# A change to a kernel

A Trainium2 kernel in Tile for eight cores. Each change is traced through the code before it is run; then its result is given, and at the end why.

## The inputs

From the reference program:

~~~python
D_MODEL = 1024
BATCH = 1
SEQ = 1024
DEPTH = 2
GRID_W = 64
CTX_LEN = 256
EPS = 1e-6
Q_BLOCK = 128
ROPE_THETA = 10000.0
F32 = jnp.float32
POOL_WINDOWS = (2, 4, 8, 16)
POOL_GROUP = D_MODEL // 8
POOL_WIDTH = POOL_GROUP * len(POOL_WINDOWS)
DIFF_HEADS = 4
DIFF_HEAD_DIM = 64
DIFF_V_DIM = 2 * DIFF_HEAD_DIM
DIFF_QK_WIDTH = DIFF_HEADS * 2 * DIFF_HEAD_DIM
DIFF_WIDTH = DIFF_HEADS * DIFF_V_DIM
AB_IN_WIDTH = POOL_WIDTH + 2 * DIFF_QK_WIDTH + DIFF_WIDTH
AB_OUT_WIDTH = POOL_WIDTH + DIFF_WIDTH
MLA_HEADS = 16
MLA_NOPE = 64
MLA_ROPE = 32
MLA_QK = MLA_NOPE + MLA_ROPE
MLA_V = 64
MLA_Q_RANK = 384
MLA_KV_RANK = 256
FFN_HIDDEN = -(-(8 * D_MODEL) // (3 * 256)) * 256
N_AB = (DEPTH + 1) // 2
N_MLA = DEPTH // 2
kernel_name = "hybrid_pool_diffattn_mla_prefix_dit"
~~~

The reference program's inputs, by name, type and shape, before any split over the cores:

~~~text
x: bfloat16 [1, 1024, 1024]
c: bfloat16 [1, 1024]
ctx: bfloat16 [1, 256, 1024]
c_ctx: bfloat16 [1024]
mod_w: bfloat16 [2, 1024, 6144]
mod_b: bfloat16 [2, 6144]
norm_mix_g: bfloat16 [2, 1024]
norm_ffn_g: bfloat16 [2, 1024]
ffn_w_gate: bfloat16 [2, 1024, 2816]
ffn_w_up: bfloat16 [2, 1024, 2816]
ffn_w_down: bfloat16 [2, 2816, 1024]
ab_w_in: bfloat16 [1, 1024, 2048]
ab_w_out: bfloat16 [1, 1024, 1024]
pool_w: bfloat16 [1, 4, 128, 128]
pool_scale: bfloat16 [1, 512]
diff_q_norm_g: bfloat16 [1, 64]
diff_k_norm_g: bfloat16 [1, 64]
diff_lam_q1: bfloat16 [1, 64]
diff_lam_k1: bfloat16 [1, 64]
diff_lam_q2: bfloat16 [1, 64]
diff_lam_k2: bfloat16 [1, 64]
diff_subln_g: bfloat16 [1, 128]
mla_w_dq: bfloat16 [1, 1024, 384]
mla_q_lat_g: bfloat16 [1, 384]
mla_w_uq: bfloat16 [1, 384, 1536]
mla_w_dkv: bfloat16 [1, 1024, 288]
mla_kv_lat_g: bfloat16 [1, 256]
mla_w_ukv: bfloat16 [1, 256, 2048]
mla_q_norm_g: bfloat16 [1, 96]
mla_k_norm_g: bfloat16 [1, 96]
mla_w_out: bfloat16 [1, 1024, 1024]
~~~

## The kernel

This version passes the check below. Parts that the changes do not touch are left out, as marked.

~~~python
import numpy as np
import concourse.bass as bass
from concourse import mybir
F32 = mybir.dt.float32
BF = mybir.dt.bfloat16
F16 = mybir.dt.float16
FR = mybir.dt.float32r
AF = mybir.ActivationFunctionType
OP = mybir.AluOpType
AX = mybir.AxisListType
ET = mybir.EngineType
DEBUG = False
DBGN = []
P = 128
EPS = 1e-6
GROUPS = [list(range(8))]
KB = 1024
def input_shard_spec():
    return {}
def _rope_tables(n_freq):
    f = (10000.0 ** (-np.arange(n_freq, dtype=np.float32) / np.float32(n_freq))).astype(np.float32)
    t = np.arange(1024)
    ang = np.concatenate([(t // 64).astype(np.float32)[:, None] * f, (t % 64).astype(np.float32)[:, None] * f], -1)
    n = 2 * n_freq
    out = np.zeros((P, 2, 10, n), np.float32)
    out[:, 0, :2] = 1.0
    out[:, 0, 2:] = np.cos(ang).reshape(8, P, n).transpose(1, 0, 2)
    out[:, 1, 2:] = np.sin(ang).reshape(8, P, n).transpose(1, 0, 2)
    return out
# ... lines 30 to 33 left out
        def full(n):
            m = np.zeros((n, n), np.float32)
            for t in range(n):
                lo, hi = max(t - w // 2, 0), min(t - w // 2 + w, n)
                m[lo:hi, t] = 1.0 / (hi - lo)
                m[t, t] -= 1.0
            return m
# ... lines 41 to 47 left out
_SZ = {F32: 4, FR: 4, BF: 2, F16: 2}
class Arena:
    def __init__(self, pool, lo, hi):
        self.pool, self.lo, self.hi, self.cur = pool, lo, hi, lo
    def t(self, shape, dt, name, bufs=1):
        n = _SZ[dt]
        for s in shape[1:]:
            n *= s
        n = (n + 31) // 32 * 32
        assert self.cur + n * bufs <= self.hi, (name, self.cur, n * bufs, self.hi)
        off = self.cur
        self.cur += n * bufs
        if bufs == 1:
            return self.pool.tile(shape, dt, name=name, tag=name, offset=off, bufs=1)
        return [self.pool.tile(shape, dt, name=f"{name}_{i}", tag=f"{name}_{i}", offset=off + i * n, bufs=1) for i in range(bufs)]
def kernel(tc, ins, outs):
    nc = tc.nc
    V, A, G, T, SY = nc.vector, nc.scalar, nc.gpsimd, nc.tensor, nc.sync
    out = outs[0]
    def dbg(name, ap):
        if DEBUG:
            d = nc.dram_tensor("dbg_" + name, list(ap.shape), ap.dtype if ap.dtype != FR else F32, kind="Internal")
            G.dma_start(out=d[tuple(slice(None) for _ in ap.shape)], in_=ap if ap.dtype != FR else ap.bitcast(F32))
            DBGN.append("dbg_" + name)
    def bc(ap, axis, n):
        u = ap.unsqueeze(axis)
        s = list(u.shape)
        s[axis] = n
        return u.to_broadcast(s)
    def allgather(pairs):
        with tc.collective(replica_groups=GROUPS, shared_outs=[d for d, _ in pairs], sems=1) as cc:
            (rv,) = cc.sems
            for d, s in pairs:
                cc.remote_dma_broadcast_einops(d, s, remote_sem=rv, repeat="R p f -> S p R f")
            cc.wait_inc(rv, 16 * len(pairs), acquire=[d for d, _ in pairs])
    def alltoall(dst, src):
        with tc.collective(replica_groups=GROUPS, shared_outs=[dst], sems=1) as cc:
            (rv,) = cc.sems
            cc.remote_dma_broadcast_einops(dst, src, remote_sem=rv, rearrange="R p S f -> S p R f")
            cc.wait_inc(rv, 16, acquire=[dst])
    def rsqrt(dst, src, scale, tmp):
        A.activation(tmp, src, AF.Ln, bias=epsc[0:src.shape[0], :], scale=scale)
        A.activation(dst, tmp, AF.Exp, scale=-0.5)
    def dep(a, b, sync=True):
        tc.add_manual_dep(a.ins, b.ins.name, mybir.DependencyInfo(
            mybir.DependencyClass.Sync if sync else mybir.DependencyClass.NoSync, mybir.DependencyReason.DATA), reason="order")
# ... lines 94 to 99 left out
    with ExitStack() as es:
# ... lines 101 to 103 left out
        def bank(i, shape, dt, name):
            return psp.tile(shape, dt, name=name, tag=f"b{i}", bufs=1)
        NRING, NG = 8, 11
        RING0, WD0, LW0, C0, TOP = 0, 64 * KB, 108 * KB, 137 * KB, 196 * KB
        A.preload_act_table_set("natural_log_exp_and_others")
        ident32 = pp.tile([P, P], F32, name="ident32")
        identb = pp.tile([P, P], BF, name="identb")
        ident16 = pp.tile([P, P], F16, name="ident16")
        onesr = pp.tile([P, P], FR, name="onesr")
        epsc = pp.tile([P, 1], F32, name="epsc")
        rowsA = pp.tile([48, P], BF, name="rowsA")
        rowsB = pp.tile([96, P], BF, name="rowsB")
        SY.dma_start(out=rowsA[0:8, :], in_=ins["c"][0].rearrange("(k p) -> k p", p=P))
        A.dma_start(out=ident32[:], in_=eye_d[:, :])
        A.dma_start(out=rowsA[8:16, :], in_=ins["c_ctx"].rearrange("(k p) -> k p", p=P))
        A.dma_start(out=rowsA[16:32, :], in_=ins["norm_mix_g"].rearrange("l (k p) -> (l k) p", p=P))
        A.dma_start(out=rowsA[32:48, :], in_=ins["norm_ffn_g"].rearrange("l (k p) -> (l k) p", p=P))
        A.dma_start(out=rowsB[:, :], in_=ins["mod_b"].rearrange("l (k p) -> (l k) p", p=P))
# ... lines 122 to 125 left out
        vecA = pp.tile([P, 48], F32, name="vecA")
        vecB = pp.tile([P, 96], F32, name="vecB")
        mv = pp.tile([P, 8, 4], F16, name="mv")
        modl = [pp.tile([P, 48, 2], F32, name=f"mod{l}") for l in range(2)]
        G1 = [pp.tile([P, 8, 2], F32, name=f"G1_{l}") for l in range(2)]
        G2 = [pp.tile([P, 8, 2], F32, name=f"G2_{l}") for l in range(2)]
        neglam = pp.tile([P, 1], F32, name="neglam")
        sublng = pp.tile([P, 1], F32, name="sublng")
        hT = pp.tile([P, 8, 160], F32, name="hT")
        sh1 = pp.tile([P, 8, 2], F16, name="sh1")
        shF = [pp.tile([P, 8, 2], F16, name=f"shF{l}") for l in range(2)]
        brow = pp.tile([2, 672], F16, name="brow")
        brT = [pp.tile([2, 2, 512], F16, name="brT")]
        cbt = [pp.tile([P, 4, 2], F16, name=f"cbt{i}") for i in range(2)]
        msk = pp.tile([2, 160], F32, name="msk")
        lg = pp.tile([5, P], BF, name="lg")
        def wslice(w, lo, n):
            return w[:, bass.ds(lo, n)].rearrange("(k p) f -> p k f", p=P)
# ... lines 144 to 201 left out
        PQ = l0.t([P, 10, 320], F32, "PQ")
        qkn = l0.t([P, 10, 2, 65], F32, "qkn")
        UD = l0.t([P, 10, 2, 64], F16, "UD")
        VA = l0.t([P, 10, 129], F16, "VA")
        QT = l0.t([P, 1280], FR, "QT")
        KT = l0.t([P, 1280], FR, "KT")
# ... lines 208 to 217 left out
        def gated(d):
            if gate[0] is not None:
                dep(d, gate[0])
            if chain[0] is not None:
                dep(d, chain[0], False)
            if chain_on[0]:
                chain[0] = d
            return d
        def warm(n, bk, nm, after=None):
            pj = bank(bk, [P, 4, 128], F32, "warm" + nm)
            for i in range(n):
                w_ = T.matmul(pj[:], ident16[:], bc(ident16[:], 1, 4), start=True, stop=True)
                if after is not None and i == 0:
                    dep(w_, after)
        def mod_mms(pm, wm, parts):
            for hf in range(2):
                for q in range(8 * parts):
                    k, hl = q // parts, q % parts
                    T.matmul(pm[:, hf * 2:hf * 2 + 2], wm[:, k, hf * 128:(hf + 1) * 128], mv[:, k, hl * 2:hl * 2 + 2],
                             start=(q == 0), stop=(q == 8 * parts - 1))
        def rope_tab(i, hf):
            sl = slice(hf * 32, hf * 32 + 32)
            so = slice(32 - hf * 32, 64 - hf * 32)
            V.tensor_tensor(tC[:, :, i, sl], rope0[:, 0], bc(growf[:, i, sl], 1, 10), OP.mult)
            G.tensor_tensor(tS[:, :, i, sl], rope0[:, 1], bc((ngrow if hf == 0 else growf)[:, i, so], 1, 10), OP.mult)
        pj_ = {}
        def proj_mm(t, bk, ks):
            if t not in pj_:
                pj_[t] = bank(bk, [P, 512], F32, f"pj{t}")
            for k in ks:
                st_ = aCc[:, k, t * 128:(t + 1) * 128] if t < 2 else aL[k // 4][:, t - 2, k % 4, :]
                T.matmul(pj_[t][:, 0:320], st_, wall[:, k, :], start=(k == 0), stop=(k == 7))
        def proj_ev(t, eng=None):
            if eng is V:
                return V.tensor_copy(PQ[:, t], pj_[t][:, 0:320])
            return A.activation(PQ[:, t], pj_[t][:, 0:320], AF.Copy)
        def rope_a(g, n):
            s = slice(2 * g, 2 * g + 2)
            sq, t1, t2 = sq_[n % 2], t1_[n % 2], t2_[n % 2]
            A.activation(sq[:], PQ[:, s, 0:128], AF.Square)
            src_ = PQ[:, s, 0:128].rearrange("p t (b d) -> p t b d", b=2)
            G.tensor_tensor(t2[:, :, :, 0:32], src_[:, :, :, 32:64], tS[:, s, :, 0:32], OP.mult)
            G.tensor_tensor(t2[:, :, :, 32:64], src_[:, :, :, 0:32], tS[:, s, :, 32:64], OP.mult)
            V.tensor_tensor(t1[:], PQ[:, s, 0:128], tC[:, s].rearrange("p t b d -> p t (b d)"), OP.mult)
            return V.reduce_sum(ssq[:, s], sq[:].rearrange("p t (b d) -> p t b d", b=2), axis=AX.X)
        def rope_b(g, n):
            s = slice(2 * g, 2 * g + 2)
            t1, t2 = t1_[n % 2], t2_[n % 2]
            rsqrt(ssq[:, s], ssq[:, s], 1.0 / 64, lnq[:, s])
            V.tensor_tensor(t1[:], t1[:], t2[:].rearrange("p t b d -> p t (b d)"), OP.add)
            V.tensor_tensor(qkn[:, s, :, 0:64], t1[:].rearrange("p t (b d) -> p t b d", b=2), bc(ssq[:, s], 3, 64), OP.mult)
        def uv(g):
            s = slice(2 * g, 2 * g + 2)
            G.tensor_copy(VA[:, s, 0:128], PQ[:, s, 192:320])
            G.tensor_copy(UD[:, s], bc(PQ[:, s, 128:192], 2, 2))
        def tr_pair(g, n):
            pt = bank(6 + n % 2, [P, 2, 2, 128], F32, f"ptq{g}")
            for b in range(2):
                for i in range(2):
                    T.transpose(out=pt[0:65, b, i, :], in_=qkn[:, 2 * g + i, b, :], identity=ident32[:])
            A.activation(KT[0:65, g * 256:(g + 1) * 256], pt[0:65, 1].rearrange("p a b -> p (a b)"), AF.Copy)
            if n % 2:
                V.tensor_copy(QT[0:65, g * 256:(g + 1) * 256], pt[0:65, 0].rearrange("p a b -> p (a b)"))
            else:
                A.activation(QT[0:65, g * 256:(g + 1) * 256], pt[0:65, 0].rearrange("p a b -> p (a b)"), AF.Copy)
# ... lines 283 to 396 left out
        PT_ = wdA.t([P, 10, 256], F16, "PT", bufs=2)
# ... lines 398 to 411 left out
        def load_gu(l, c, part=None):
            if part == 1:
                gated(SY.dma_start(out=wu_t[l, c][:], in_=ins["ffn_w_up"][l, :, c * 256:(c + 1) * 256].rearrange("(k p) f -> p k f", p=P)))
                return
            o = RING0 + (c % NRING) * 8 * KB
            g_ = big.tile([P, 8, 256], BF, name=f"wg{l}_{c}", tag=f"wg{l}_{c}", offset=o, bufs=1)
            u_ = big.tile([P, 8, 256], BF, name=f"wu{l}_{c}", tag=f"wu{l}_{c}", offset=o + 4 * KB, bufs=1)
            gated(SY.dma_start(out=g_[:], in_=ins["ffn_w_gate"][l, :, c * 256:(c + 1) * 256].rearrange("(k p) f -> p k f", p=P)))
            if part is None:
                gated(SY.dma_start(out=u_[:], in_=ins["ffn_w_up"][l, :, c * 256:(c + 1) * 256].rearrange("(k p) f -> p k f", p=P)))
            wg_t[l, c], wu_t[l, c] = g_, u_
# ... lines 423 to 430 left out
        def l1_latent_loads():
            gated(SY.dma_start(out=wdkv[:], in_=ins["mla_w_dkv"][0].rearrange("(k p) f -> p k f", p=P)))
            gated(SY.dma_start(out=wdq[:], in_=ins["mla_w_dq"][0].rearrange("(k p) f -> p k f", p=P)))
            gated(SY.dma_start(out=wukv[:], in_=wslice(ins["mla_w_ukv"][0], pid * 256, 256)))
            gated(SY.dma_start(out=wuq[:], in_=wslice(ins["mla_w_uq"][0], pid * 192, 192)))
            gated(SY.dma_start(out=lg[0:2, :], in_=ins["mla_kv_lat_g"][0].rearrange("(k p) -> k p", p=P)))
            gated(SY.dma_start(out=lg[2:5, :], in_=ins["mla_q_lat_g"][0].rearrange("(k p) -> k p", p=P)))
# ... lines 438 to 453 left out
        def mod_blocks(bs):
            if bs[0] == 0:
                anch["pm"] = bank(5, [P, 5, 4], F32, "pmx")
            pm = anch["pm"]
            for b in bs:
                mod_mms(pm[:, b], wmx[:, b], 1)
            if bs[-1] == 4:
                anch["pool"] = V.tensor_copy(msx[:].rearrange("p (b f) -> p b f", b=5), pm[:])
# ... lines 462 to 488 left out
        def nk(u):
            return 2 if u == 0 else 10
        def max_pieces(n, after=None):
# ... lines 492 to 498 left out
                    def f(qi=qi, t=t, c=c, nch=nch):
                        w = min(512, w_all - c * 512)
                        sn = bank(sncnt[0] % 3, [P, 512], F32, f"sn{sncnt[0]}")
                        sncnt[0] += 1
                        T.matmul(sn[:, 0:w], QT[:, t * 128:(t + 1) * 128], KT[:, c * 512:c * 512 + w], start=True, stop=True)
                        mxt = mx_[(2 * n + qi) % 3]
                        r_ = V.reduce_max(mxt[:, c:c + 1], sn[:, 0:w], axis=AX.X)
                        if after is not None:
                            dep(r_, after)
                        if c == nch - 1:
                            V.reduce_max(mn_[n % 3][:, qi, 64:65], mxt[:, 0:nch], axis=AX.X, negate=True)
                    out_.append(f)
            return out_
        def max_tr(n):
            u = units[n]
            pm = bank(6, [P, 2, 128], F32, f"pmn{n}")
            for qi in range(2):
                T.transpose(out=pm[0:65, qi, :], in_=mn_[n % 3][:, qi, :], identity=ident32[:])
            A.activation(QT[64:65, u * 256:(u + 1) * 256], pm[64:65].rearrange("p a b -> p (a b)"), AF.Copy)
        def st_group(n, g):
            u = units[n]
            st = bank(3 + stcnt[0] % 2, [P, 2, 256], F32, f"st{stcnt[0]}")
            stcnt[0] += 1
            for j in range(2):
                i = 2 * g + j
                T.matmul(st[:, j, :], KT[:, i * 128:(i + 1) * 128], QT[:, u * 256:(u + 1) * 256], start=True, stop=True)
            return A.activation(PT_[n % 2][:, 2 * g:2 * g + 2, :], st[:], AF.Exp)
# ... lines 526 to 531 left out
                    def f(qi=qi, i=i):
                        T.matmul(po[:, qi, 0:129], PT_[n % 2][:, i, qi * 128:(qi + 1) * 128], VA[:, i, :], start=(i == 0), stop=(i == nk(u) - 1))
                    out_.append(f)
            def fin():
                V.reciprocal(rc_[n % 2][:].unsqueeze(2), po[:, :, 128:129])
                V.tensor_tensor(on_[n % 2][:], po[:, :, 0:128], bc(rc_[n % 2][:], 2, 128), OP.mult)
            def tr():
                pt = bank(6, [P, 2, 128], F16, f"pto{n}")
                for qi in range(2):
                    T.transpose(out=pt[:, qi, :], in_=on_[n % 2][:, qi, :], identity=ident16[:])
                if u == 0:
                    A.activation(osend[:, :, 128:160], pt[:].rearrange("p t (s f) -> p (t s) f", s=4), AF.Copy)
                else:
                    A.activation(osend[:, 2 * u - 2:2 * u, 0:128], pt[:], AF.Copy)
            return out_, fin, tr
        pw_ = {}
        def wo_mm(ms, ks):
            for m in ms:
                if m // 3 not in pw_:
                    pw_[m // 3] = bank((7, 5, 6)[m // 3], [P, 3, 160], F32, f"pwo{m // 3}")
            for k in ks:
                for m in ms:
                    w_ = T.matmul(pw_[m // 3][:, m % 3, :], wo[:, k, m * 128:(m + 1) * 128], mix[:, k, :], start=(k == 0 and m % 3 == 0),
                                  stop=(k == 7), skip_group_check=True)
            return w_
        cbn = [0]
        def row_bias(nm, bks, nv, col, parts, dst, off):
# ... lines 559 to 562 left out
            def mm(i):
                if i == 0:
                    t[0] = bank(bks[0], [P, 4, 2], F32, "c" + nm)
                w_, j, wd_ = tl[i]
                for k in range(8):
                    T.matmul(t[0][0:wd_, i, 0:nv], w_[:, k, j:j + wd_], col[:, k, 0:nv], start=(k == 0), stop=(k == 7))
                if i == n - 1:
                    full = n if wd_ == 128 else n - 1
                    V.tensor_copy(cb_[:, 0:full, 0:nv], t[0][:, 0:full, 0:nv])
                    if full < n:
                        V.tensor_copy(cb_[0:wd_, full, 0:nv], t[0][0:wd_, full, 0:nv])
            def row():
                pr = bank(bks[1], [2, 512], F32, nm)
                for i, (_, _, wd_) in enumerate(tl):
                    T.matmul(pr[0:nv, i * 128:i * 128 + wd_], cb_[0:wd_, i, 0:nv], ident16[0:wd_, 0:wd_], start=True, stop=True)
                m = (n - 1) * 128 + tl[-1][2]
                V.tensor_copy(dst[:, off:off + m], pr[0:nv, 0:m])
            return [lambda i=i: mm(i) for i in range(n)] + [row]
        brF = {0: brT[0], 1: brT[0][0:1]}
        def ffn_bias(l, c, bks):
            return row_bias(f"pfb{l}_{c}", bks, 2 if l == 0 else 1, shF[l], (wg_t[l, c], wu_t[l, c]), brF[l][:, c], 0)
        def spread(ops, n):
            for _ in range(min(n, len(ops))):
                ops.pop(0)()
        def ffn_tiles(l, NT, ar):
            t = {}
            t["fT"] = ar.t([P, 8, NT], F16, f"fT{l}")
            t["hid"] = ar.t([P, 22, NT], F16, f"hid{l}")
            return t
        wd_t = {}
        stt = {}
        def load_wd(l, b):
            w_ = big.tile([P, 22, 256], BF, name=f"wd{l}_{b}", tag=f"wd{l}_{b}", offset=WD0 + b * 11 * KB, bufs=1)
            for q in range(2):
                gated(SY.dma_start(out=w_[:, q * 11:(q + 1) * 11], in_=ins["ffn_w_down"][l, q * 1408:(q + 1) * 1408, b * 256:(b + 1) * 256].rearrange("(k p) f -> p k f", p=P)))
            wd_t[l, b] = w_
        def ffn(l, NT, ar, tt, residual, started, after_gu, pre_block, after_block):
# ... lines 600 to 614 left out
            def gu_banks(c):
                bg, bu = ((1, 3), (2, 4), (5, 6))[c % 3]
                pgu[c] = (bank(bg, [P, 2, NT], F32, f"pg{l}_{c}"), bank(bu, [P, 2, NT], F32, f"pu{l}_{c}"))
            ORD = [0, 3, 6, 1, 4, 7, 2, 5]
            def gu_k(c, k, src, fin):
                for w_, p_ in zip((wg_t[l, c], wu_t[l, c]), pgu[c]):
                    for i in range(2):
                        T.matmul(p_[:, i, :], w_[:, k, i * 128:(i + 1) * 128], src[:, k, :], start=(k == ORD[0] and i == 0), stop=(fin and k == ORD[7]),
                                 skip_group_check=True)
            def first(k):
                if k == ORD[0]:
                    gu_banks(0)
                T.matmul(pss[:, 0:NT], onesr[:], hsq[:, k], start=(k == ORD[0]), stop=(k == ORD[7]))
                gu_k(0, k, hGf, False)
            LAG = 3
            for n, m in enumerate(ORD):
                residual(m)
                A.activation(hsq[:, m], hT[:, m, 0:NT], AF.Square)
                if n % 2:
                    A.activation(hGf[:, m, 0:128], hT[:, m, 0:128], AF.Copy, scale=Gv[:, m, 0:1])
                else:
                    V.tensor_scalar(hGf[:, m, 0:128], hT[:, m, 0:128], Gv[:, m, 0:1], None, op0=OP.mult)
# ... lines 637 to 643 left out
            for k in ORD:
                gu_k(1, k, hGf, False)
            A.activation(ln[:], pss[:, 0:NT], AF.Ln, bias=epsc[:], scale=1.0 / 1024)
            if nv == 2:
# ... lines 648 to 652 left out
            for c in range(2):
                for gi in range(2):
                    for i in range(2):
                        o = gi * 256 + i * 128
                        T.matmul(pgu[c][gi][:, i, :], brF[l][:, c, o:o + 128], st2[:], start=False, stop=True, skip_group_check=True)
            for n, k in enumerate(ORD):
                V.tensor_tensor(hg[:, k], hT[:, k, 0:NT], rs[:], OP.mult)
# ... lines 660 to 668 left out
            for c in range(NG):
# ... lines 670 to 673 left out
                else:
                    gu_banks(c)
                    g_in, u_in = pgu[c]
                    if c == 2:
                        for k in ORD:
                            gu_k(c, k, fT, True)
                    else:
                        for w_, p_ in ((wg_t[l, c], g_in), (wu_t[l, c], u_in)):
# ... lines 682 to 684 left out
                if c < 3:
                    load_gu(l, NRING + c)
                elif c < 7 and l == 0:
                    load_wd(l, c - 3)
                sg, gu = sg_[c % 2], gu_[c % 2]
# ... lines 690 to 710 left out
        def l1_loads():
# ... lines 712 to 721 left out
            wo1 = st1["wo1"] = big.tile([P, 8, 1024], BF, name="wo1", tag="wo1", offset=LW0, bufs=1)
# ... lines 723 to 733 left out
            G.tensor_tensor(gcol[0:64, :], gcq[:, 0:1], gcq[:, 1:2], OP.mult)
            tCq = cA.t([P, 8, 32], F32, "tCq")
            tSq = cA.t([P, 8, 32], F32, "tSq")
            tCk = cA.t([P, 10, 32], F32, "tCk")
            tSk = cA.t([P, 10, 32], F32, "tSk")
            for hf in range(2):
                a, o_ = hf * 16, 16 - hf * 16
                sl = slice(a, a + 16)
                G.tensor_tensor(tCq[:, :, sl], rope1[:, 0, 2:10], bc(gf[:, 0, 64 + a:80 + a], 1, 8), OP.mult)
                G.tensor_tensor(tCk[:, :, sl], rope1[:, 0], bc(gf[:, 1, 64 + a:80 + a], 1, 10), OP.mult)
                sg0 = ngf[:, 0, o_:o_ + 16] if hf == 0 else gf[:, 0, 64 + o_:80 + o_]
                sg1 = ngf[:, 1, o_:o_ + 16] if hf == 0 else gf[:, 1, 64 + o_:80 + o_]
                G.tensor_tensor(tSq[:, :, sl], rope1[:, 1, 2:10], bc(sg0, 1, 8), OP.mult)
                G.tensor_tensor(tSk[:, :, sl], rope1[:, 1], bc(sg1, 1, 10), OP.mult)
            lgT = cA.t([P, 5], F32, "lgT")
            wukf = cA.t([P, 2, 256], F16, "wukf")
            wuqf = cA.t([P, 3, 192], F16, "wuqf")
            st1.update(gcol=gcol, tCq=tCq, tSq=tSq, tCk=tCk, tSk=tSk, lgT=lgT, wukf=wukf, wuqf=wuqf)
            st1["hG"] = cA.t([P, 8, 160], F16, "hG")
            st1["hsq1"] = [cA.t([P, 160], FR, f"hsq1_{i}") for i in range(8)]
        def l1_lat():
            lgT, wukf, wuqf = st1["lgT"], st1["wukf"], st1["wuqf"]
            plg = bank(7, [P, 512], BF, "plg")
            T.transpose(out=plg[:, 0:5], in_=lg[:, :], identity=identb[0:5, 0:5])
            V.tensor_copy(lgT[:], plg[:, 0:5])
            for i in range(2):
                G.tensor_scalar(st1["wukf"][:, i], wukv[:, i], lgT[:, i:i + 1], None, op0=OP.mult)
            for i in range(3):
                G.tensor_scalar(st1["wuqf"][:, i], wuq[:, i], lgT[:, 2 + i:3 + i], None, op0=OP.mult)
        def l1_down_banks():
            st1["pss"] = bank(0, [P, 512], F32, "pss1")
            st1["pc"] = bank(1, [P, 2, 160], F32, "pc")
            st1["pkr"] = bank(2, [P, 512], F32, "pkr")
            st1["pq"] = bank(3, [P, 3, 128], F32, "pq")
        def l1_scale(ar, m):
            hG, hsq = st1["hG"], st1["hsq1"][m]
            V.tensor_scalar(hG[:, m, 0:128], hT[:, m, 0:128], G1[1][:, m, 0:1], None, op0=OP.mult)
            V.tensor_scalar(hG[:, m, 128:160], hT[:, m, 128:160], G1[1][:, m, 1:2], None, op0=OP.mult)
            A.activation(hsq[:], hT[:, m], AF.Square)
        def l1_down(ar, m):
            hG, hsq = st1["hG"], st1["hsq1"][m]
            if m == 0:
                l1_down_banks()
            T.matmul(st1["pss"][:, 0:160], onesr[:], hsq[:], start=(m == 0), stop=(m == 7))
            for i in range(2):
                T.matmul(st1["pc"][:, i, :], wdkv[:, m, i * 128:(i + 1) * 128], hG[:, m, :], start=(m == 0 and i == 0), stop=False, skip_group_check=True)
            T.matmul(st1["pkr"][0:32, 0:160], wdkv[:, m, 256:288], hG[:, m, :], start=(m == 0), stop=False, skip_group_check=True)
            for i in range(3):
                T.matmul(st1["pq"][:, i, :], wdq[:, m, i * 128:(i + 1) * 128], hG[:, m, 0:128], start=(m == 0 and i == 0), stop=False, skip_group_check=True)
        def after_attn0():
            ar0 = Arena(big, C0, TOP)
# ... lines 785 to 791 left out
            for c in (6, 7):
                load_gu(0, c)
            chain[0], chain_on[0] = None, False
            wo_mm(range(8), range(2, 4))
            spread(bops, 99)
            for g in range(2):
                s = slice(2 * g, 2 * g + 2)
                V.scalar_tensor_tensor(oc[:, s], orecv[:, 4 * g + 1:4 * g + 4:2, :], neglam[:, 0:1], orecv[:, 4 * g:4 * g + 3:2, :], op0=OP.mult, op1=OP.add)
                A.activation(osq[:, s], oc[:, s], AF.Square)
                pss = bank(3 + g, [P, 512], F32, f"psso{g}")
                T.matmul(pss[:, 0:320], onesr[:], osq[:, s].rearrange("p a b -> p (a b)"), start=True, stop=True)
                rsqrt(ors[:, s].rearrange("p a b -> p (a b)"), pss[:, 0:320], 1.0 / 128, oln[:, s].rearrange("p a b -> p (a b)"))
                V.scalar_tensor_tensor(mix[:, 4 + 2 * g:6 + 2 * g, :], oc[:, s], sublng[:, 0:1], ors[:, s], op0=OP.mult, op1=OP.mult)
            warm(6, 2, "d")
            def res(m):
                wo_mm([m], range(4, 8))
                p_ = pw_[m // 3][:, m % 3, :]
                V.scalar_tensor_tensor(hT[:, m, 0:128], p_[:, 0:128], modl[0][:, 16 + m, 0:1], xTo[:, m, 0:128], op0=OP.mult, op1=OP.add)
                V.scalar_tensor_tensor(hT[:, m, 128:160], p_[:, 128:160], modl[0][:, 16 + m, 1:2], xTo[:, m, 128:160], op0=OP.mult, op1=OP.add)
            ffn(0, 160, ar0, f0t, res, l1_loads, l1_lat, l1_scale, l1_down)
        NU = len(units)
        with tc.manual_schedule(engines={ET.PE, ET.Pool}):
# ... lines 814 to 822 left out
            for i in (1, 4, 2, 5):
                mp[i]()
            mq = [f for n in range(1, NU) for f in max_pieces(n)]
            for _ in range(2):
                mq.pop(0)()
            max_tr(0)
            prev = ptr = None
            bops, started = [], []
            for n in range(NU):
                pv, fin, tr = prev if prev else ([], None, None)
                ng = nk(units[n]) // 2
                for g in range(ng):
# ... lines 835 to 837 left out
                    last = g == ng - 1
                    if not mq and not started:
                        started.append(1)
                        bs_ = [ffn_bias(0, 0, (0, 1)), ffn_bias(0, 1, (2, 0)), row_bias("pb0", (1, 2), 2, sh1, (wdkv,), brow, 0),
                               row_bias("pb1", (0, 1), 2, sh1, (wdq,), brow, 288)]
                        for i, b_ in enumerate(bs_):
                            bops += b_[0:2] + (bs_[i - 1][-1:] if i else []) + b_[2:-1]
                        bops += [lambda: None] + bs_[-1][-1:]
                    spread(bops, 3)
                    if (n, g) in ((0, 1), (0, 3), (1, 0)):
                        pool_tiles({1: (0, 1), 3: (2, 3, 4, 5), 0: (6, 7, 8, 9)}[g])
                    if g == min(3, ng - 1) and n + 1 < NU:
                        max_tr(n + 1)
                    if g == min(2, ng - 1) and ptr:
                        ptr()
                    for _ in range(len(pv) if last else min(5, len(pv))):
                        pv.pop(0)()
                    if fin and not pv:
                        fin()
                        fin = None
                    for _ in range(2 if n == 0 else 1):
                        if mq:
                            mq.pop(0)()
                ptr = tr
                prev = pv_pieces(n)
                if n == 1:
# ... lines 864 to 871 left out
            for f in pv:
                f()
            ptr()
            fin()
            tr()
# ... lines 877 to 881 left out
        kv = Arena(big, C0 + 26 * KB, C0 + 38 * KB)
        cq = Arena(big, cA.cur - 7680, TOP)
        lnh = ca.t([P, 160], F32, "lnh")
        std2 = ca.t([2, 160], F16, "std2")
# ... lines 886 to 898 left out
        with tc.manual_schedule(engines={ET.PE}):
# ... lines 900 to 905 left out
            for i in range(2):
                T.matmul(pc[:, i, :], brow[:, i * 128:(i + 1) * 128], std2[:], start=False, stop=True, skip_group_check=True)
            T.matmul(pkr[0:32, 0:160], brow[:, 256:288], std2[:], start=False, stop=True, skip_group_check=True)
            for i in range(3):
                T.matmul(pq[:, i, :], brow[:, 288 + i * 128:416 + i * 128], std2[:, 0:128], start=False, stop=True, skip_group_check=True)
            A.activation(csq[:], pc[:], AF.Square)
            pcs = bank(4, [P, 512], F32, "pcs")
# ... lines 913 to 922 left out
            KN = cb.t([P, 10, 2, 97], F16, "KN")
            QN = cb.t([P, 8, 2, 97], F16, "QN")
            VA1 = kv.t([P, 10, 2, 65], F16, "VA1")
            KT1 = kv.t([P, 2, 1280], F16, "KT1")
            QT1 = kv.t([P, 2, 1024], F16, "QT1")
            mn1 = cq.t([P, 2, 97], F16, "mn1", bufs=3)
            G.memset(KN[:, :, :, 96:97], 1.0)
            G.memset(QN[:, :, :, 96:97], 0.0)
            G.memset(VA1[:, :, :, 64:65], 1.0)
            for m_ in mn1:
                G.memset(m_[:, :, 0:96], 0.0)
            G.memset(KT1[96:128], 0.0)
            G.memset(QT1[96:128], 0.0)
            A.activation(qsq[:], pq[:], AF.Square)
            pqs = bank(5, [P, 512], F32, "pqs")
            for i in range(3):
                T.matmul(pqs[:, 0:128], onesr[:], qsq[:, i], start=(i == 0), stop=(i == 2))
            V.scalar_tensor_tensor(qln[:], pqs[:, 0:128], 1.0 / 384, evar[:, 0:128], op0=OP.mult, op1=OP.add)
            A.activation(qln[:], qln[:], AF.Ln)
            A.activation(qrs[:], qln[:], AF.Exp, scale=-0.5)
            qo = V.tensor_tensor(qown[:], pq[:], bc(qrs[:], 1, 3), OP.mult)
            warm(6, 6, "j")
            with tc.collective(replica_groups=GROUPS, shared_outs=[call[:], krall[:], qall[:]], sems=2) as cc:
                r0, r1 = cc.sems
                cc.remote_dma_broadcast_einops(call[:], cown[:].rearrange("p a b -> p (a b)"), remote_sem=r0, repeat="R p f -> S p R f")
                cc.remote_dma_broadcast_einops(krall[:], krown[:], remote_sem=r0, repeat="R p f -> S p R f")
                cc.remote_dma_broadcast_einops(qall[:], qown[:].rearrange("p a b -> p (a b)"), remote_sem=r1, repeat="R p f -> S p R f")
                cc.wait_inc(r0, 32, acquire=[call[:], krall[:]])
                cc.wait_inc(r1, 16, acquire=[qall[:]])
        dbg("call", call[:])
        dbg("qall", qall[:])
        wukf, wuqf, gcol, tCq, tSq, tCk, tSk = (st1[n] for n in ("wukf", "wuqf", "gcol", "tCq", "tSq", "tCk", "tSk"))
        cv = call[:].rearrange("p r (i f) -> p r i f", i=2)
        cctx = ca.t([P, 2, 8, 32], F16, "cctx")
        krctx = ca.t([32, 8, 32], F16, "krctx")
        def ctile(t, c):
            if t < 2:
                return cctx[:, c].rearrange("p r f -> p (r f)")[:, t * 128:(t + 1) * 128]
            return cv[:, t - 2, c, 0:128]
        def krtile(t):
            if t < 2:
                return krctx[:].rearrange("p r f -> p (r f)")[:, t * 128:(t + 1) * 128]
            return krall[:, t - 2, 0:128]
        krt = ca.t([P, 10, 32], F32, "krt")
        krs = ca.t([P, 10, 32], F32, "krs")
        ssr = ca.t([P, 10], F32, "ssr")
        kr1 = ca.t([P, 10, 32], F32, "kr1")
        kr2 = ca.t([P, 10, 32], F32, "kr2")
        ssk = ca.t([P, 10, 2], F32, "ssk")
        lnk = ca.t([P, 10, 2], F32, "lnk")
        ksq_ = ca.t([P, 2, 2, 64], F32, "ksq", bufs=3)
        qs2_ = cq.t([P, 2, 2, 96], F32, "qs2", bufs=2)
        qr_ = cq.t([P, 2, 2, 32], F32, "qr", bufs=2)
        qt_ = cq.t([P, 2, 2, 2, 32], F32, "qt", bufs=2)
        ssQ = cq.t([P, 8, 2], F32, "ssQ")
        lnQ = cq.t([P, 8, 2], F32, "lnQ")
        pkv, ptk, pq4, ptq = {}, {}, {}, {}
        def k_mm(g, n):
            pk = bank(n, [P, 2, 256], F32, f"pk{g}")
            for i in range(2):
                t = 2 * g + i
                for c in range(2):
                    T.matmul(pk[:, i, :], ctile(t, c), wukf[:, c, :], start=(c == 0), stop=(c == 1))
            pkv[g] = pk[:].rearrange("p t (h d) -> p t h d", h=2)
        def k_sq(g, n):
            A.activation(ksq_[n % 3][:], pkv[g][:, :, :, 0:64], AF.Square)
            V.reduce_sum(ssk[:, 2 * g:2 * g + 2], ksq_[n % 3][:], axis=AX.X)
        def k_va(g):
            A.activation(VA1[:, 2 * g:2 * g + 2, :, 0:64], pkv[g][:, :, :, 64:128], AF.Copy)
        def k_n(g):
            s = slice(2 * g, 2 * g + 2)
            V.tensor_tensor(KN[:, s, :, 0:64], pkv[g][:, :, :, 0:64], bc(ssk[:, s], 3, 64), OP.mult)
        def k_tr(g, n):
            ptk[g] = bank(6 - n % 2, [P, 4, 128], F16, f"ptk{g}")
            for i in range(2):
                for h in range(2):
                    T.transpose(out=ptk[g][0:97, h * 2 + i, :], in_=KN[:, 2 * g + i, h, :], identity=ident16[:])
        def k_ev(g, eng):
            dst, src = KT1[0:97, :, g * 256:(g + 1) * 256], ptk[g][0:97].rearrange("p (h t) f -> p h (t f)", h=2)
            if eng is V:
                V.tensor_scalar(dst, src, gcol[:, 0:1], None, op0=OP.mult)
            else:
                A.activation(dst, src, AF.Copy, scale=gcol[:, 0:1])
        qv = qall[:].rearrange("p r (i f) -> p r i f", i=3)
        def q_mm(g, bk):
            pq2 = bank(bk, [P, 2, 256], F32, f"pq2{g}")
            for i in range(2):
                for c in range(3):
                    T.matmul(pq2[:, i, 0:192], qv[:, 2 * g + i, c, :], wuqf[:, c, :], start=(c == 0), stop=(c == 2))
            pq4[g] = pq2[:, :, 0:192].rearrange("p t (h d) -> p t h d", h=2)
        def q_sq(g):
            s = slice(2 * g, 2 * g + 2)
            qs2, qr, qt = qs2_[g % 2], qr_[g % 2], qt_[g % 2]
            A.activation(qr[:], pq4[g][:, :, :, 64:96], AF.Copy)
            qg = A.activation(qs2[:], pq4[g], AF.Square)
            st1.setdefault("qgate", qg)
            G.tensor_tensor(qt[:, 0], qr[:], bc(tCq[:, s], 2, 2), OP.mult)
            G.tensor_tensor(qt[:, 1, :, :, 0:16], qr[:, :, :, 16:32], bc(tSq[:, s, 0:16], 2, 2), OP.mult)
            G.tensor_tensor(qt[:, 1, :, :, 16:32], qr[:, :, :, 0:16], bc(tSq[:, s, 16:32], 2, 2), OP.mult)
            G.tensor_tensor(qt[:, 0], qt[:, 0], qt[:, 1], OP.add)
        def q_red(g):
            s = slice(2 * g, 2 * g + 2)
            V.reduce_sum(ssQ[:, s], qs2_[g % 2][:], axis=AX.X)
            rsqrt(ssQ[:, s], ssQ[:, s], 1.0 / 96, lnQ[:, s])
        def q_n(g):
            s = slice(2 * g, 2 * g + 2)
            V.tensor_tensor(QN[:, s, :, 0:64], pq4[g][:, :, :, 0:64], bc(ssQ[:, s], 3, 64), OP.mult)
            V.tensor_tensor(QN[:, s, :, 64:96], qt_[g % 2][:, 0], bc(ssQ[:, s], 3, 32), OP.mult)
        def q_tr(g):
            pt = bank(6, [P, 4, 128], F16, f"ptq1{g}")
            for i in range(2):
                for h in range(2):
                    T.transpose(out=pt[0:97, h * 2 + i, :], in_=QN[:, 2 * g + i, h, :], identity=ident16[:])
            A.activation(QT1[0:97, :, g * 256:(g + 1) * 256], pt[0:97].rearrange("p (h t) f -> p h (t f)", h=2), AF.Copy)
        def q_rest(g):
            q_mm(g, 7)
            q_sq(g)
            q_red(g)
            q_n(g)
        with tc.manual_schedule(engines={ET.PE, ET.Activation, ET.DVE, ET.Pool}):
            warm(9, 4, "k", qo)
            A.activation(krctx[:], krall[:, :, 128:160], AF.Copy)
            V.tensor_copy(cctx[:], cv[:, :, :, 128:160].rearrange("p r i f -> p i r f"))
            pk2 = bank(5, [P, 10, 32], F32, "pk2")
            k_mm(1, 0)
            for t in [2, 3, 4, 5, 6, 7, 8, 9, 0, 1]:
                T.matmul(pk2[:, t, :], krtile(t), ident16[0:32, 0:32], start=True, stop=True)
            k_mm(2, 1)
            k_mm(3, 2)
            k_mm(4, 3)
            k_mm(0, 4)
            q_mm(0, 7)
            warm(5, 6, "l")
            k_sq(1, 0)
            A.activation(krs[:], pk2[:], AF.Square)
            A.activation(krt[:], pk2[:], AF.Copy)
            V.reduce_sum(ssr[:], krs[:], axis=AX.X)
            G.tensor_tensor(kr2[:, :, 0:16], krt[:, :, 16:32], tSk[:, :, 0:16], OP.mult)
            G.tensor_tensor(kr2[:, :, 16:32], krt[:, :, 0:16], tSk[:, :, 16:32], OP.mult)
# ... lines 1062 to 1080 left out
            for n, g in enumerate(order):
                k_tr(g, n)
                k_ev(g, V if n in (1, 4) else A)
                if n == 2:
                    warm(1, 0, "m")
                    q_tr(0)
                if n in (0, 1):
                    k_va((2, 3)[n])
                warm(1, 0, f"n{n}")
            k_va(4)
            k_va(0)
# ... lines 1092 to 1102 left out
        PT1 = at.t([P, 10, 2, 128], F16, "PT1", bufs=2)
        mx1 = at.t([P, 2, 3], F32, "mx1", bufs=3)
        on1 = at.t([P, 2, 64], F16, "on1", bufs=2)
        rc1 = at.t([P, 2], F32, "rc1", bufs=2)
        cnt = [0, 0]
        def mx_pieces(t):
            out_ = []
            for h in range(2):
                for c in range(2):
                    def f(h=h, c=c):
                        sn = bank(cnt[0] % 3, [P, 512], F32, f"s1n{cnt[0]}")
                        cnt[0] += 1
                        T.matmul(sn[:], QT1[:, h, t * 128:(t + 1) * 128], KT1[:, h, c * 512:(c + 1) * 512], start=True, stop=True)
                        V.reduce_max(mx1[t % 3][:, h, c:c + 1], sn[:], axis=AX.X)
                    out_.append(f)
            def f2():
                sn = bank(cnt[0] % 3, [P, 2, 256], F32, f"s1n{cnt[0]}")
                cnt[0] += 1
                for h in range(2):
                    T.matmul(sn[:, h, :], QT1[:, h, t * 128:(t + 1) * 128], KT1[:, h, 1024:1280], start=True, stop=True)
                V.reduce_max(mx1[t % 3][:, :, 2:3], sn[:], axis=AX.X)
                V.reduce_max(mn1[t % 3][:, :, 96:97], mx1[t % 3][:], axis=AX.X, negate=True)
            out_.append(f2)
            return out_
        def mx_tr(t):
            pm = bank(6, [P, 2, 128], F16, f"p1mn{t}")
            for h in range(2):
                T.transpose(out=pm[0:97, h, :], in_=mn1[t % 3][:, h, :], identity=ident16[:])
            A.activation(QT1[96:97, :, t * 128:(t + 1) * 128], pm[96:97], AF.Copy)
        def st1_group(t, g):
            st = bank(3 + cnt[1] % 2, [P, 2, 2, 128], F32, f"s1t{cnt[1]}")
            cnt[1] += 1
            for j in range(2):
                for h in range(2):
                    i = 2 * g + j
                    T.matmul(st[:, j, h, :], KT1[:, h, i * 128:(i + 1) * 128], QT1[:, h, t * 128:(t + 1) * 128], start=True, stop=True)
            A.activation(PT1[t % 2][:, 2 * g:2 * g + 2], st[:], AF.Exp)
        def pv1_pieces(t):
            po = bank(5, [P, 2, 256], F32, f"p1o{t}")
            out_ = []
            for h in range(2):
                for i in range(10):
                    def f(h=h, i=i):
                        T.matmul(po[:, h, 0:65], PT1[t % 2][:, i, h, :], VA1[:, i, h, :], start=(i == 0), stop=(i == 9))
                    out_.append(f)
            def fin():
                V.reciprocal(rc1[t % 2][:].unsqueeze(2), po[:, :, 64:65])
                for h in range(2):
                    A.activation(on1[t % 2][:, h], po[:, h, 0:64], AF.Copy, scale=rc1[t % 2][:, h:h + 1])
            def tr():
                pt = bank(7, [P, 128], F16, f"p1to{t}")
                T.transpose(out=pt[:], in_=on1[t % 2][:].rearrange("p h d -> p (h d)"), identity=ident16[:])
                A.activation(osend1[:, t, :], pt[:], AF.Copy)
            return out_, fin, tr
        fo = {}
        def finish_block(ar, m):
# ... lines 1159 to 1164 left out
            if gi == 3:
                A.activation(f_[:, hs], po[:, hs], AF.Copy)
            elif h == 1:
                A.activation(f_[:], po[:], AF.Copy)
            if h == 1:
                allgather([(fr[:], f_[:])])
            if m == 4:
                dep(store(0), stt[4])
            elif h == 1 and m > 1:
                store(gi)
        def store(g):
            return SY.dma_start(out=out[0, :, g * 256:g * 256 + 256].rearrange("(r p) f -> p r f", p=P), in_=fo[g][2][:])
        def after_attn1():
            ar1 = Arena(big, C0 + 4 * KB, TOP)
            f1t = ffn_tiles(1, 128, ar1)
            spread(bops1, 99)
            warm(2, 2, "a")
            def res(m):
                p_ = bank((6, 5, 7)[m // 3], [P, 128], F32, f"pw1{m}")
                for k in range(8):
                    T.matmul(p_[:], st1["wo1"][:, k, m * 128:(m + 1) * 128], orecv1[:, k, :], start=(k == 0), stop=(k == 7))
                V.scalar_tensor_tensor(hT[:, m, 0:128], p_[:], modl[1][:, 16 + m, 0:1], hT[:, m, 0:128], op0=OP.mult, op1=OP.add)
            ffn(1, 128, ar1, f1t, res, lambda: None, lambda: None, lambda ar, m: None, finish_block)
        with tc.manual_schedule(engines={ET.PE}):
            for n, f in enumerate(mx_pieces(0)):
                f()
                if n == 2:
                    q_rest(1)
            bops1 = []
            mq = [f for t in range(1, 8) for f in mx_pieces(t)]
            for _ in range(2):
                mq.pop(0)()
            mx_tr(0)
            prev = ptr = None
            for t in range(8):
                pv, fin, tr = prev if prev else ([], None, None)
                for g in range(5):
                    st1_group(t, g)
                    if (t, g) in ((0, 1), (1, 2), (2, 3)):
                        q_tr(t + 1)
                    if (t, g) in ((0, 3), (1, 4)):
                        q_rest(t + 2)
                    if (t, g) == (6, 1):
                        b0_, b1_ = ffn_bias(1, 0, (0, 1)), ffn_bias(1, 1, (2, 0))
                        bops1 += b0_[:-1] + b1_[0:1] + b0_[-1:] + b1_[1:]
                    spread(bops1, 1)
                    if g == 3 and t + 1 < 8:
                        mx_tr(t + 1)
                    if g == 2 and ptr:
                        ptr()
                    for _ in range(min(5, len(pv))):
                        pv.pop(0)()
                    if fin and not pv:
                        fin()
                        fin = None
                    for _ in range(2 if t == 0 else 1):
                        if mq:
                            mq.pop(0)()
                ptr = tr
                prev = pv1_pieces(t)
            pv, fin, tr = prev
            ptr()
            for f in pv:
                f()
            fin()
            tr()
            alltoall(orecv1[:], osend1[:])
            after_attn1()
        dbg("orecv1", orecv1[:])
~~~

## The check

Each version is built for the chip and then run in the instruction-level simulator with its race detector on. The run must end, and the outputs must be finite and agree with the reference within bounds. A version can fail by a data race, a semaphore race, a deadlock, NaN or inf, wrong values, a read of memory that it has not written, or a refusal by the build. The simulator fills memory that was never written with NaN and refuses most reads of bytes that still belong to an earlier tile. Tile gives a tile its slot at its first write; tiles of one tag take their slots in the order in which the code first writes them, while other ready work may be reordered; a deadlock over slots is found when the kernel is built.

## Change 1, to the kernel above

~~~diff
--- before.py
+++ after.py
@@ -941,7 +941,7 @@
             A.activation(qln[:], qln[:], AF.Ln)
             A.activation(qrs[:], qln[:], AF.Exp, scale=-0.5)
             qo = V.tensor_tensor(qown[:], pq[:], bc(qrs[:], 1, 3), OP.mult)
-            warm(6, 6, "j")
+            warm(5, 6, "j")
             with tc.collective(replica_groups=GROUPS, shared_outs=[call[:], krall[:], qall[:]], sems=2) as cc:
                 r0, r1 = cc.sems
                 cc.remote_dma_broadcast_einops(call[:], cown[:].rearrange("p a b -> p (a b)"), remote_sem=r0, repeat="R p f -> S p R f")
@@ -972,7 +972,8 @@
         lnk = ca.t([P, 10, 2], F32, "lnk")
         ksq_ = ca.t([P, 2, 2, 64], F32, "ksq", bufs=3)
         qs2_ = cq.t([P, 2, 2, 96], F32, "qs2", bufs=2)
-        qr_ = cq.t([P, 2, 2, 32], F32, "qr", bufs=2)
+        qb_ = cq.t([P, 2, 2, 96], F32, "qb", bufs=2)
+        lm = [None, None]
         qt_ = cq.t([P, 2, 2, 2, 32], F32, "qt", bufs=2)
         ssQ = cq.t([P, 8, 2], F32, "ssQ")
         lnQ = cq.t([P, 8, 2], F32, "lnQ")
@@ -1012,22 +1013,25 @@
             pq4[g] = pq2[:, :, 0:192].rearrange("p t (h d) -> p t h d", h=2)
         def q_sq(g):
             s = slice(2 * g, 2 * g + 2)
-            qs2, qr, qt = qs2_[g % 2], qr_[g % 2], qt_[g % 2]
-            A.activation(qr[:], pq4[g][:, :, :, 64:96], AF.Copy)
+            qs2, qb, qt = qs2_[g % 2], qb_[g % 2], qt_[g % 2]
+            A.activation(qb[:], pq4[g], AF.Copy)
             qg = A.activation(qs2[:], pq4[g], AF.Square)
             st1.setdefault("qgate", qg)
-            G.tensor_tensor(qt[:, 0], qr[:], bc(tCq[:, s], 2, 2), OP.mult)
-            G.tensor_tensor(qt[:, 1, :, :, 0:16], qr[:, :, :, 16:32], bc(tSq[:, s, 0:16], 2, 2), OP.mult)
-            G.tensor_tensor(qt[:, 1, :, :, 16:32], qr[:, :, :, 0:16], bc(tSq[:, s, 16:32], 2, 2), OP.mult)
+            G.tensor_tensor(qt[:, 0], qb[:, :, :, 64:96], bc(tCq[:, s], 2, 2), OP.mult)
+            G.tensor_tensor(qt[:, 1, :, :, 0:16], qb[:, :, :, 80:96], bc(tSq[:, s, 0:16], 2, 2), OP.mult)
+            G.tensor_tensor(qt[:, 1, :, :, 16:32], qb[:, :, :, 64:80], bc(tSq[:, s, 16:32], 2, 2), OP.mult)
             G.tensor_tensor(qt[:, 0], qt[:, 0], qt[:, 1], OP.add)
         def q_red(g):
             s = slice(2 * g, 2 * g + 2)
-            V.reduce_sum(ssQ[:, s], qs2_[g % 2][:], axis=AX.X)
+            r_ = V.reduce_sum(ssQ[:, s], qs2_[g % 2][:], axis=AX.X)
+            if lm[1] is not None:
+                dep(r_, lm[1], False)
             rsqrt(ssQ[:, s], ssQ[:, s], 1.0 / 96, lnQ[:, s])
         def q_n(g):
             s = slice(2 * g, 2 * g + 2)
-            V.tensor_tensor(QN[:, s, :, 0:64], pq4[g][:, :, :, 0:64], bc(ssQ[:, s], 3, 64), OP.mult)
-            V.tensor_tensor(QN[:, s, :, 64:96], qt_[g % 2][:, 0], bc(ssQ[:, s], 3, 32), OP.mult)
+            e = V if g == 0 else G
+            e.tensor_tensor(QN[:, s, :, 0:64], qb_[g % 2][:, :, :, 0:64], bc(ssQ[:, s], 3, 64), OP.mult)
+            e.tensor_tensor(QN[:, s, :, 64:96], qt_[g % 2][:, 0], bc(ssQ[:, s], 3, 32), OP.mult)
         def q_tr(g):
             pt = bank(6, [P, 4, 128], F16, f"ptq1{g}")
             for i in range(2):
@@ -1040,7 +1044,7 @@
             q_red(g)
             q_n(g)
         with tc.manual_schedule(engines={ET.PE, ET.Activation, ET.DVE, ET.Pool}):
-            warm(9, 4, "k", qo)
+            warm(6, 4, "k", qo)
             A.activation(krctx[:], krall[:, :, 128:160], AF.Copy)
             V.tensor_copy(cctx[:], cv[:, :, :, 128:160].rearrange("p r i f -> p i r f"))
             pk2 = bank(5, [P, 10, 32], F32, "pk2")
@@ -1113,7 +1117,10 @@
                         sn = bank(cnt[0] % 3, [P, 512], F32, f"s1n{cnt[0]}")
                         cnt[0] += 1
                         T.matmul(sn[:], QT1[:, h, t * 128:(t + 1) * 128], KT1[:, h, c * 512:(c + 1) * 512], start=True, stop=True)
-                        V.reduce_max(mx1[t % 3][:, h, c:c + 1], sn[:], axis=AX.X)
+                        r_ = V.reduce_max(mx1[t % 3][:, h, c:c + 1], sn[:], axis=AX.X)
+                        if lm[0] is not None:
+                            dep(r_, lm[0], False)
+                            lm[0] = None
                     out_.append(f)
             def f2():
                 sn = bank(cnt[0] % 3, [P, 2, 256], F32, f"s1n{cnt[0]}")
@@ -1121,7 +1128,7 @@
                 for h in range(2):
                     T.matmul(sn[:, h, :], QT1[:, h, t * 128:(t + 1) * 128], KT1[:, h, 1024:1280], start=True, stop=True)
                 V.reduce_max(mx1[t % 3][:, :, 2:3], sn[:], axis=AX.X)
-                V.reduce_max(mn1[t % 3][:, :, 96:97], mx1[t % 3][:], axis=AX.X, negate=True)
+                lm[0] = lm[1] = V.reduce_max(mn1[t % 3][:, :, 96:97], mx1[t % 3][:], axis=AX.X, negate=True)
             out_.append(f2)
             return out_
         def mx_tr(t):
@@ -1188,26 +1195,26 @@
         with tc.manual_schedule(engines={ET.PE}):
             for n, f in enumerate(mx_pieces(0)):
                 f()
-                if n == 2:
-                    q_rest(1)
-            bops1 = []
+            bops1, started1 = [], []
             mq = [f for t in range(1, 8) for f in mx_pieces(t)]
-            for _ in range(2):
+            for _ in range(3):
                 mq.pop(0)()
+            q_rest(1)
             mx_tr(0)
             prev = ptr = None
             for t in range(8):
                 pv, fin, tr = prev if prev else ([], None, None)
                 for g in range(5):
                     st1_group(t, g)
-                    if (t, g) in ((0, 1), (1, 2), (2, 3)):
-                        q_tr(t + 1)
-                    if (t, g) in ((0, 3), (1, 4)):
-                        q_rest(t + 2)
-                    if (t, g) == (6, 1):
+                    if (t, g) in ((0, 4), (2, 1), (4, 1)):
+                        q_tr(1 + t // 2)
+                    if (t, g) in ((1, 3), (3, 3)):
+                        q_rest(2 + t // 2)
+                    if not mq and not started1:
+                        started1.append(1)
                         b0_, b1_ = ffn_bias(1, 0, (0, 1)), ffn_bias(1, 1, (2, 0))
                         bops1 += b0_[:-1] + b1_[0:1] + b0_[-1:] + b1_[1:]
-                    spread(bops1, 1)
+                    spread(bops1, 2)
                     if g == 3 and t + 1 < 8:
                         mx_tr(t + 1)
                     if g == 2 and ptr:
@@ -1217,15 +1224,14 @@
                     if fin and not pv:
                         fin()
                         fin = None
-                    for _ in range(2 if t == 0 else 1):
-                        if mq:
-                            mq.pop(0)()
+                    if mq:
+                        mq.pop(0)()
                 ptr = tr
                 prev = pv1_pieces(t)
             pv, fin, tr = prev
-            ptr()
             for f in pv:
                 f()
+            ptr()
             fin()
             tr()
             alltoall(orecv1[:], osend1[:])
~~~

### Trace

1. The hunks, in order.
- `warm(6, 6, "j")` becomes 5: one matmul fewer on bank 6.
- `qr_` ([P,2,2,32] F32, two buffers) becomes `qb_` ([P,2,2,96] F32, two buffers) in arena `cq`; a list `lm` is added.
- `q_sq`: ScalarE copies all 96 columns of `pq4[g]` to `qb`; GpSimd reads slices 64:96, 80:96 and 64:80.
- `q_red`: a NoSync edge from the reduction to `lm[1]`.
- `q_n`: reads `qb_` instead of PSUM, on VectorE for g = 0 and GpSimd otherwise.
- `warm(9, 4, "k", qo)` becomes 6, bank 4.
- `mx_pieces`: NoSync edge from the next reduction to `lm[0]`; `f2` sets `lm[0]` and `lm[1]`.
- Last loop: three pieces popped before the loop rather than two, `q_rest(1)` moved, `q_tr` and `q_rest` at new (t, g), `bops1` started when `mq` is empty, two bias ops per group, one `mq` pop per group throughout.
- Tail: `ptr()` after the last `pv` pieces.

2. The warm counts. Each `warm` matmul has `start=True, stop=True` into its own tile, which nothing printed reads. In `warm(6, 4, "k", qo)` the dependency sits on i == 0, still issued. These two lines change time only.

3. Space in `cq`. Before, the printed tiles take 3·416 (`mn1`) + 3072 (`qs2`) + 1024 (`qr`) + 2048 (`qt`) + 128 (`ssQ`, `lnQ`) = 7520 B. After, `qb` takes 2·1536 = 3072, so the sum is 9568 B. The arena starts at `cA.cur - 7680`, so it now ends 1888 B beyond `cA.cur` and needs that much under `TOP`. The base of `cA` is in an omitted part, so the limit cannot be formed; growth is 2048 B. This stays open, and small.

4. Operands of `q_sq` and `q_n`. Could GpSimd be handed PSUM? The Trainium skill's PSUM page says GpSimd cannot touch PSUM. `e.tensor_tensor(QN[:, s, :, 0:64], qb_[g % 2][:, :, :, 0:64], bc(ssQ[:, s], 3, 64), OP.mult)` has `QN`, `qb_` and `ssQ`, all SBUF arena tiles; shapes are [P,2,2,64] throughout. The second line has `qt_[g % 2][:, 0]`, [P,2,2,32], and `QN` 64:96. Legal.
The slices agree with the old ones: `qr` 16:32 is `qb` 80:96 and `qr` 0:16 is `qb` 64:80. `qb` is fully written by `A.activation(qb[:], pq4[g], AF.Copy)` before any of these reads; Tile tracks the edge.

5. The `qb` buffers. g = 0 and 2 share buffer 0, g = 1 and 3 share buffer 1. `q_rest(2)` is called at (1,3), after the readers of g = 0 were traced; `q_rest(3)` at (3,3), after those of g = 1. The write waits for tracked readers. Closed by `qb_[g % 2]`.

6. The `lm` edges: can they cycle? `dep(a, b)` makes a follow b, as in `dep(w_, after)`. `lm[0] = lm[1] = V.reduce_max(mn1[...], negate=True)` exists before every instruction that later takes it as b, so edges point backwards in the traced order. For `q_red(0)`, called in the earlier block, `lm[1]` is None. `q_rest(1)` takes the negate of tile 0, all of whose inputs are traced already. No cycle. All are VectorE instructions, so NoSync asks only for queue order, and the data edges remain Tile's.

7. The piece count. `mx_pieces(t)` gives 2·2 + 1 = 5 pieces. `mq` holds tiles 1..7, 35 pieces: numbers 1–5 are tile 1, 6–10 tile 2, 16–20 tile 4, 26–30 tile 6. Three are popped before the loop, then one at the end of each (t, g).
`mx_tr(t+1)` at g == 3 needs 5(t+1) pieces: popped by then are 3 + 5t + 3 = 5t + 6. Enough by one, at t = 0 (6 against 5) and at t = 6, where the 35 are out after (6,1).

8. Who writes `QT1` before those pieces read it? A piece of tile t reads `QT1[:, h, t * 128:(t + 1) * 128]` on all 128 partitions. `G.memset(QT1[96:128], 0.0)` fills partitions 96–127 only. Partitions 0–96 of columns g·256..g·256+255 come from `q_tr(g)`: `A.activation(QT1[0:97, :, g * 256:(g + 1) * 256], ...)`. So tile 2 needs `q_tr(1)`, tile 4 `q_tr(2)`, tile 6 `q_tr(3)`.
- `q_tr(3)` at (4,1): 23 pieces are out after t = 3; (4,0) pops 24, (4,1) pops 25 after `q_tr(3)`, (4,2) pops 26. In time.
- `q_tr(2)` at (2,1): 13 out after t = 1; (2,0) pops 14, (2,1) pops 15, (2,2) pops 16. In time.
- `q_tr(1)` at (0,4): 3 out before the loop; (0,0) pops 4, (0,1) pops 5, (0,2) pops 6, (0,3) pops 7. Piece 6 is tile 2, h = 0, c = 0, and piece 7 is tile 2, h = 0, c = 1. Both come before the `q_tr(1)` of (0,4). Not in time.

9. Could another line have written those columns? Before the change `q_tr(1)` stood at (0,1), where 2 + 2 = 4 pieces were out and the pops of (0,1) were 5 and 6: just in time. That was the one call with g = 1 in the printed code, and the diff moves it. `q_rest(1)` only fills `QN`, not `QT1`. `q_tr(0)`, in the previous block, writes columns 0:256. The omitted lines of that block cannot sensibly hold `q_tr(1)`, since `q_rest(1)`, which fills its `QN` input, comes after that block both before and after the change.
Could scheduling heal it? The block is `manual_schedule(engines={ET.PE})`, so PE keeps the traced order, and the matmul is traced before the write. Tile's dependency is then write-after-read: the ScalarE write of `q_tr(1)` waits for the matmul, not the reverse. The matmul of piece 6 therefore reads partitions 0–95 of `QT1[:, 0, 256:384]` with no write of this tile behind them, on every schedule.

10. The rest, briefly. Empty `mq` is first seen at (6,2), where `bops1` starts; its ten ops on banks 0, 1, 2 follow the last `sn` use, and `spread(bops1, 99)` in `after_attn1` covers any left. Moving `ptr()` behind the last pieces lets the tile-6 transpose follow the tile-7 matmuls; `on1[0]` and `on1[1]` are separate, and `tr()` still follows, so bank 7 keeps its order. Bank 7 users `q_mm(2, 7)` at (1,3) and `p1to0` at (2,2) are ordered by tracing. `row_bias` and `pv_pieces` are partly left out and not needed here.

11. Weighing. The open space sum of step 3 is only a possibility. The read of step 8 is certain: a matmul takes `QT1` columns 256:384 two groups before `q_tr(1)` writes them. Those bytes are either never written (NaN) or an earlier tile's in that arena, which the simulator refuses. NaN in the maxima would be the consequence, met after the read itself. The forecast is a failure by a read of unwritten memory.

Verdict before the run: it reads memory that it has not written, or goes out of bounds (chance of passing: 3 in 100).

### Result

The version read memory that it had not written, or went out of bounds.

~~~text
concourse.bass_interp.WorkerFailure: Worker process crashed during simulation: 1 (exit code 1), 2 (exit code 1), 3 (exit code 1), 4 (exit code 1), 5 (exit code 1), 6 (exit code 1), 7 (exit code 1), 8 (exit code 1)
Worker 1 raised RuntimeError: Attempt to read data for sbuf tensor QT1_2295 (id: 203) accessed memory that's potentially conflicting with
- KT_202 (line 61, id: 77)
(The other workers' errors are in this exception's `raised`, and on stderr.)
~~~

## Trying a fix

Step 8 found this fault. `QT1_2295` is the tensor whose columns 256:384 piece 6 reads before `q_tr(1)`; the message names layer 0's `KT_202` (line 61) as conflicting, so those bytes still count as that earlier tile's. Piece 6 leaves at (0,2), so `q_tr(1)` must be issued by then.

~~~diff
--- before.py
+++ after.py
@@ -1207,5 +1207,5 @@
                 for g in range(5):
                     st1_group(t, g)
-                    if (t, g) in ((0, 4), (2, 1), (4, 1)):
+                    if (t, g) in ((0, 2), (2, 1), (4, 1)):
                         q_tr(1 + t // 2)
                     if (t, g) in ((1, 3), (3, 3)):
~~~

At (0,2) `q_tr(1)` is traced before that group's pop of piece 6, and `q_rest(1)` has already been traced before the loop. The other two calls precede pieces 16 and 26. Bank 6 now goes to `mx_tr(0)`, `q_tr(1)`, then `mx_tr(1)`, each evacuated by its own ScalarE copy. No space changes, and the build already accepted `cq`. What remains is a second fault hidden in the moved `q_n` or the `lm` edges, which looks unlikely. Chance of passing: 91 in 100.

The patched version passed the check.

The pass confirms that `q_tr(1)` at (0,2), ahead of piece 6, removes the refused read, and it shows no second fault in the moved `q_n` or the `lm` edges; the patched version was not run on a chip. This cures the fault. It gives up only the late place of `q_tr(1)`, which now stands two groups earlier than in change 1. The other two calls already precede their first reading pieces, so no further place needs mending.

## Why change 1 failed

The deciding rule, that most reads of bytes still belonging to an earlier tile are refused, this matmul's among them, is the checker's. Before the change, (0,0) popped pieces 3 and 4, and `q_tr(1)` at (0,1) came just ahead of 5 and 6.

A chip would be harmed too: by the code's order the matmul takes leftover bytes as fp16 and gives wrong row maxima. How far the output would move was not run; normalisation cancels a finite shift unless it overflows or underflows.

The trace in hindsight. The forecast was right, and step 8 decided it. One detail is false, without effect on the forecast: step 7 calls the count enough by one at t = 6 too, but `mq` holds only 35 pieces, so there it is exactly enough, 35 against 35. The other recounts hold: 5t + 6 pops before `mx_tr(t+1)` for t up to 5, 7520 and 9568 bytes in `cq`, 1888 beyond. The result settles step 11's alternative: the bytes belonged to an earlier tile. The run reached simulation, which settles step 3's space doubt. Step 9's claim about the omitted block ("cannot sensibly hold") was an inference from `q_rest(1)`, and the refused read bears it out. Steps 6 and 10 rested partly on left-out lines, for where `q_red(0)` is called and for the bias count of ten; the patched version's pass shows no fault there.

To carry over. When a change alters how many queued pieces are popped per group, or moves a call that writes their operand, number the pieces and check that the first piece reading each column block is popped after that block's writer, for every such writer.
